# A change to a kernel

A Trainium2 kernel in Tile. Each change is traced through the code before it is run; then its result is given, and at the end why.

## The inputs

From the reference program:

~~~python
D_MODEL = 1024
BATCH = 1
SEQ = 1024
DEPTH = 1
N_HEADS = 8
HEAD_DIM = 64
ATT_WIDTH = N_HEADS * HEAD_DIM
PATTERNS = ((128, 1), (512, 4), (2048, 16))
SSM_GROUPS = 16
SSM_GROUP_CH = 16
SSM_WIDTH = SSM_GROUPS * SSM_GROUP_CH
SSM_STATE = 64
D_FF = 2048
CONV_W = 3
IN_WIDTH = 3 * ATT_WIDTH + SSM_WIDTH + 2 * D_MODEL
EPS = 1e-6
NEG_INF = -1e30
kernel_name = "gated_dilated_attn_s5_hybrid_block"
_drawn_inputs = setup_inputs
def setup_inputs(seed: int = 0) -> dict:
    key = jax.random.key(seed)
    ks = jax.random.split(key, 32)
    f32 = jnp.float32
    L, D, G, N, C = DEPTH, D_MODEL, SSM_GROUPS, SSM_STATE, SSM_GROUP_CH
    nrm = lambda k, shape, sc: jax.random.normal(k, shape, f32) * sc
    inp = {}
    inp["x"] = nrm(ks[0], (BATCH, SEQ, D), 1.0)
    inp["c"] = nrm(ks[1], (BATCH, D), 1.0)
    inp["w_ada"] = nrm(ks[2], (L, D, 6 * D), 0.5 * D ** -0.5)
    inp["b_ada"] = nrm(ks[3], (L, 6 * D), 0.02)
    inp["g_mix"] = 1.0 + nrm(ks[4], (L, D), 0.02)
    inp["w_in"] = nrm(ks[5], (L, D, IN_WIDTH), D ** -0.5)
    inp["b_gate"] = nrm(ks[6], (L, 2 * D), 0.02)
    inp["a_re"] = -0.5 + nrm(ks[7], (L, G, N), 0.01)
    inp["a_im"] = jnp.pi * jnp.arange(N, dtype=f32)[None, None, :] + nrm(ks[8], (L, G, N), 0.01)
    inp["log_dt"] = jax.random.uniform(ks[9], (L, G), f32, math.log(1e-3), math.log(1e-1))
    inp["b_re"] = nrm(ks[10], (L, G, N, C), (2 * C) ** -0.5)
    inp["b_im"] = nrm(ks[11], (L, G, N, C), (2 * C) ** -0.5)
    inp["c_re"] = nrm(ks[12], (L, G, C, N), (2 * N) ** -0.5)
    inp["c_im"] = nrm(ks[13], (L, G, C, N), (2 * N) ** -0.5)
    inp["d_skip"] = nrm(ks[14], (L, SSM_WIDTH), 1.0)
    inp["w_glu"] = nrm(ks[15], (L, SSM_WIDTH, SSM_WIDTH), SSM_WIDTH ** -0.5)
    inp["b_glu"] = nrm(ks[16], (L, SSM_WIDTH), 0.02)
    inp["w_proj_att"] = nrm(ks[17], (L, ATT_WIDTH, D), ATT_WIDTH ** -0.5)
    inp["w_proj_ssm"] = nrm(ks[18], (L, SSM_WIDTH, D), SSM_WIDTH ** -0.5)
    inp["w_out"] = nrm(ks[19], (L, D, D), D ** -0.5)
    inp["g_ffn"] = 1.0 + nrm(ks[20], (L, D), 0.02)
    inp["w_up"] = nrm(ks[21], (L, D, 2 * D_FF), D ** -0.5)
    inp["w_conv"] = nrm(ks[22], (L, CONV_W, D_FF), CONV_W ** -0.5)
    inp["b_conv"] = nrm(ks[23], (L, D_FF), 0.02)
    inp["w_down"] = nrm(ks[24], (L, D_FF, D), D_FF ** -0.5)
    inp["g_final"] = 1.0 + nrm(ks[25], (D,), 0.02)
    return inp
def setup_inputs(seed=0):
    import zlib
    import numpy as np
    out = dict(_drawn_inputs(seed))
    spreads = {}
    factors = {'b_ada': 3.139,
     'g_mix': 8.0,
     'b_gate': 8.0,
     'a_re': 64.0,
     'a_im': 64.0,
     'log_dt': 64.0,
     'b_re': 64.0,
     'b_im': 64.0,
     'c_re': 64.0,
     'c_im': 64.0,
     'b_glu': 30.879,
     'g_ffn': 8.0,
     'b_conv': 23.106,
     'g_final': 7.808}
    for name, (base, spread) in spreads.items():
        noise = np.random.default_rng([zlib.crc32(name.encode()), seed]).standard_normal(out[name].shape)
        drawn = base * np.exp(spread * noise) if base else spread * noise
        out[name] = __import__('jax').numpy.asarray(drawn.astype(out[name].dtype))
    for name, factor in factors.items():
        out[name] = (out[name] * factor).astype(out[name].dtype)
    return out
~~~

## The kernel

This version passes the check below. Parts that the changes do not touch are left out, as marked.

~~~python
import math
from contextlib import ExitStack
import numpy as np
import concourse.bass as bass
import concourse.tile as tile
from concourse import mybir
from concourse.masks import make_identity
F32 = mybir.dt.float32
R32 = mybir.dt.float32r
AF = mybir.ActivationFunctionType
OP = mybir.AluOpType
PSUM = bass.MemoryType.PSUM
P = 128
D = 1024
S = 1024
KT = D // P
HF = 512
NH = 8
HD = 64
G = 16
NS = 64
C = 16
T = 8
J = S // T
DFF = 2048
FT = DFF // P
EPS = 1e-6
BIG = 1e30
C_BADA, C_GMIX, C_GFFN, C_GFIN, C_BGATE, C_BGLU, C_BCONV, C_WCONV = 0, 48, 56, 64, 72, 88, 90, 106
NCOL = 154
TWO_PI = 2.0 * math.pi
# ... lines 32 to 34 left out
MAGIC = 1.5 * 2.0 ** 23
PI_IN = 3.1415925
class Weights:
    def __init__(self, b, items):
        self.b, self.items = b, items
        self.raw, self.done, self.nl, self.ns = {}, {}, 0, 0
        self.deep = False
        self.wide = len(items)
    def _load_to(self, n):
# ... lines 44 to 50 stand in the diff
            b.nc.sync.dma_start(t[:, :cols], ap)
            self.raw[self.nl] = t
            self.nl += 1
    def _split_to(self, n):
        b, nc = self.b, self.b.nc
        while self.ns < min(n, len(self.items)):
# ... lines 57 to 70 stand in the diff
    def get(self, i):
        self._split_to(i + 1)
        return self.done.pop(i)
    def prefetch(self, n):
        self._split_to(n)
class Builder:
    def __init__(self, tc, I, O):
        self.tc, self.nc, self.I, self.O = tc, tc.nc, I, O
        self.clock = 0.0
        self.bg = []
    def unit(self, us):
        self.clock += us
        for t in list(self.bg):
            while t in self.bg and t[1] <= self.clock:
                try:
                    t[1] = self.clock + next(t[0])
                except StopIteration:
# ... lines 88 to 100 stand in the diff
        return self.pgA.tile(shape, dt, name=name, tag="A")
    def B(self, shape, dt, name="pgB"):
        return self.pgB.tile(shape, dt, name=name, tag="B")
    def tp(self, dt=F32, shape=None):
        return self.tpp.tile(shape or [P, HF], dt, name="tp", tag="tp")
    def mm3(self, ps, wh, wl, xh, xl, first, last):
        nc = self.nc
        nc.tensor.matmul(ps, wh, xh, start=first, stop=False)
        nc.tensor.matmul(ps, wh, xl, start=False, stop=False)
        nc.tensor.matmul(ps, wl, xh, start=False, stop=last)
    def group(self, ps, w, kt, X, hf, c0=0):
        for k in range(kt):
            xh, xl = X(k, hf)
            self.mm3(ps, w[:, 0, c0 + k * P:c0 + (k + 1) * P], w[:, 1, c0 + k * P:c0 + (k + 1) * P],
                     xh, xl, k == 0, k == kt - 1)
            yield 0.65
    def run(self, gen):
        for us in gen:
            self.unit(us)
def body(tc, I, O, dbg=None):
    b = Builder(tc, I, O)
    nc = tc.nc
    with ExitStack() as ctx:
        ctx.enter_context(tc.manual_schedule())
        cst = ctx.enter_context(tc.tile_pool(name="cst", bufs=1))
        b.whl = ctx.enter_context(tc.tile_pool(name="whl", bufs=2))
        b.pgA = ctx.enter_context(tc.tile_pool(name="pgA", bufs=17))
        b.pgB = ctx.enter_context(tc.tile_pool(name="pgB", bufs=6))
        b.raw = ctx.enter_context(tc.tile_pool(name="raw", bufs=1))
        b.psum = ctx.enter_context(tc.tile_pool(name="psum", bufs=1, space=PSUM))
        b.dram = ctx.enter_context(tc.tile_pool(name="dram", bufs=1, space=bass.MemoryType.DRAM))
# ... lines 132 to 140 stand in the diff
        pg1 = p1.enter_context(tc.tile_pool(name="pg1", bufs=1))
        b.tpp = p1.enter_context(tc.tile_pool(name="tp1", bufs=2))
        xs = []
        for k in range(KT):
            xt = b.B([P, S], F32, "xk") if k < 6 else pg1.tile([P, S], F32, name=f"x{k}")
            nc.sync.dma_start(xt, I["xT"][k])
            xs.append(xt)
        items = []
        for p in range(4):
            items += [(I["wq"][p], 1024), (I["wk"][p], 1024)]
# ... lines 151 to 159 stand in the diff
        for m in range(FT):
            items += [(I["wup"][m], 1024), (I["wup"][FT + m], 1024)]
        i_dn = len(items)
        for _ in range(2):
# ... lines 164 to 170 stand in the diff
        nc.vector.memset(b.nones, -1.0)
        b.epsc = cst.tile([P, 1], F32, name="epsc")
        nc.vector.memset(b.epsc, EPS)
        mod = cst.tile([P, 48], F32, name="mod")
# ... lines 175 to 184 stand in the diff
            t = b.A([P, 2, D], F32, "ada")
            wa = I["wada"]
            nc.sync.dma_start(t, bass.AP(tensor=wa.tensor, offset=wa.offset + k * P * D,
                                         ap=[[D, P], [D * D, 2], [1, D]]))
            adas.append(t)
        def load_wv(i):
            t = b.raw.tile([P, 1024], F32, name="wraw", tag="wraw") if i % 2 else \
                pg1.tile([P, 1024], F32, name="wvx", tag="wvx")
            nc.sync.dma_start(t, I["wv"][i])
            wvr.append(t)
# ... lines 195 to 199 left out
        nps = [b.ps("mm") for _ in range(2)]
# ... lines 201 to 217 left out
        def split_wv(i):
            raw = wvr[i]
# ... lines 220 to 226 left out
        for hf in range(2):
# ... lines 228 to 231 left out
        vps = [b.ps(t) for t in ("mm", "mm", "s", "s", "t", "t", "o", "o")]
# ... lines 233 to 251 left out
        p2 = ExitStack()
        pS = p2.enter_context(tc.tile_pool(name="pS", bufs=1))
        b.tpp = p2.enter_context(tc.tile_pool(name="tp2", bufs=2))
        V = [b.A([P, 8, 2, P], R32, "V") for _ in range(4)]
        W.prefetch(1)
        for t in range(0, 8, 2):
            for p in range(4):
                for e in range(2):
                    src = vps[t + e].rearrange("p (h d) -> p h d", h=8)[:, 2 * p:2 * p + 2]
                    nc.scalar.activation(V[p][:, t + e, :, 0:HD], src, AF.Copy)
                for e in range(2):
                    src = vps[t + e].rearrange("p (h d) -> p h d", h=8)[:, 2 * p:2 * p + 2]
# ... lines 264 to 266 left out
        iw = 0
        QK = {}
        def gen_qk(p):
# ... lines 270 to 277 left out
                ps = b.ps("mm")
# ... lines 279 to 288 left out
            for hf in range(2):
                ps = b.ps("mm")
                yield from b.group(ps, w, KT, U, hf)
                hs = slice(hf * HF, (hf + 1) * HF)
                nc.scalar.activation(kh[0:64, 0, hs], ps[0:64], AF.Copy)
                nc.scalar.activation(kh[64:128, 1, hs], ps[64:128], AF.Copy)
# ... lines 295 to 298 left out
        usd = [b.dram.tile([P, T, J], F32, name=f"usd{q}") for q in range(2)]
        def gen_us():
            for m in range(2):
                i = iw + 8 + m
                w = W.get(i)
                W.prefetch(i + 2)
                ur = b.B([P, T, J], F32, "usr")
                for hf in range(2):
# ... lines 307 to 313 stand in the diff
        b.spawn(s5_coefficients(nc, spar, pw, ff, AA, b.tp()[:, :96].rearrange("p (i g) -> p i g", g=8)))
        b.run(gen_qk(0))
        b.drain()
        Oat = []
        def gen_fill():
            for p in range(1, 4):
                yield from gen_qk(p)
            yield from gen_us()
            yield from gen_3a()
        iw3 = 10
        Tm = []
        def Oa(k, hf):
            return Oat[k][:, 0, hf * HF:(hf + 1) * HF], Oat[k][:, 1, hf * HF:(hf + 1) * HF]
        def gen_3a():
            for m in range(KT):
                i = iw3 + 2 * m
                wg = W.get(i)
                W.prefetch(i + 2)
# ... lines 332 to 334 left out
                for hf in range(2):
                    hs = slice(hf * HF, (hf + 1) * HF)
                    ps = b.ps("mm")
                    yield from b.group(ps, wg, KT, U, hf)
                    nc.scalar.activation(tm[:, hs], ps, AF.Sigmoid, bias=cols[:, C_BGATE + m:C_BGATE + m + 1])
                if m == 0:
                    yield None
                wp = W.get(i + 1)
                W.prefetch(i + 3)
                for hf in range(2):
                    hs = slice(hf * HF, (hf + 1) * HF)
                    ps = b.ps("s")
                    yield from b.group(ps, wp, 4, Oa, hf)
                    nc.vector.tensor_mul(tm[:, hs], ps, tm[:, hs])
        fill = gen_fill()
        attention(b, V, QK, Oat, pS, ident, mcol, fill)
        p2.close()
        if dbg == "att":
            for p in range(4):
                for q in range(2):
                    nc.sync.dma_start(O["dbg"][p, q], Oat[p][:, q].bitcast(F32))
            return
# ... lines 357 to 417 stand in the diff
        Tm.clear()
        if dbg == "merged":
            for m in range(KT):
                for q in range(2):
                    nc.sync.dma_start(O["dbg"][m, q], merged[m][:, q].bitcast(F32))
            nc.sync.dma_start(O["mod"], mod)
            return
# ... lines 425 to 454 stand in the diff
                if k < KT:
                    if u2[k] is None:
                        u2[k] = b.A([P, 2, S], R32, "u2")
                    ts[k] = b.tp()
                    mod_a(nc, u2[k][:, 0, hs], h[k][:, hs], ts[k], gs2[:, k:k + 1], acc[:, hs], mod[:, 24 + k:25 + k])
                if k > 0:
                    mod_b(nc, u2[k - 1][:, 0, hs], u2[k - 1][:, 1, hs], ts[k - 1], mod[:, 23 + k:24 + k])
                yield 1.3 if hf else 3.0
        for hf in range(2):
            for m in range(KT):
# ... lines 465 to 476 stand in the diff
            return u2[k][:, 0, hf * HF:(hf + 1) * HF], u2[k][:, 1, hf * HF:(hf + 1) * HF]
        def conv_gate(m, hf, pa, pv):
            wc = [cols[:, C_WCONV + j * FT + m:C_WCONV + j * FT + m + 1] for j in range(3)]
            bc = cols[:, C_BCONV + m:C_BCONV + m + 1]
            c0 = b.tp()
            nc.scalar.activation(c0, pa, AF.Identity, bias=bc, scale=wc[0])
            e = edge[:, m % 4]
            if hf == 0:
                nc.scalar.activation(e, pa[:, HF - 2:HF], AF.Copy)
            for j in (1, 2):
                nc.vector.scalar_tensor_tensor(c0[:, j:], pa[:, :HF - j], wc[j], c0[:, j:], op0=OP.mult, op1=OP.add)
                if hf == 1:
                    nc.vector.scalar_tensor_tensor(c0[:, :j], e[:, 2 - j:], wc[j], c0[:, :j], op0=OP.mult, op1=OP.add)
            nc.scalar.activation(c0, c0, AF.Silu)
            nc.vector.tensor_mul(f[m // 2][:, m % 2, hf * HF:(hf + 1) * HF], pv, c0)
        def up(m, hf, wa, wv_):
            pa = b.ps("mm")
            b.run(b.group(pa, wa, KT, X2, hf))
            pv = b.ps("s")
            b.run(b.group(pv, wv_, KT, X2, hf))
            conv_gate(m, hf, pa, pv)
        f += [b.A([P, 2, S], F32, "f")]
        ws = [W.get(i_up), W.get(i_up + 1)]
        W.prefetch(i_up + 4)
        up(0, 0, *ws)
        ws += [W.get(i_up + 2), W.get(i_up + 3)]
# ... lines 503 to 508 stand in the diff
                f.append(b.A([P, 2, S], F32, "f"))
            wa = W.get(i)
            wv_ = W.get(i + 1)
            W.prefetch(i + 3)
            for hf in range(2):
                up(m, hf, wa, wv_)
# ... lines 515 to 556 stand in the diff
    nc.scalar.activation(r, ps, AF.Abs_reciprocal_sqrt, bias=b.epsc, scale=-1.0 / D)
    t = b.tp()
    nc.scalar.activation(t, r, AF.Square, scale=math.sqrt(0.5 / D))
    nc.vector.scalar_tensor_tensor(t, ps, -EPS * D, t, op0=OP.add, op1=OP.mult)
    nc.vector.scalar_tensor_tensor(r, t, 1.5, r, op0=OP.add, op1=OP.mult)
def mod_a(nc, hi, x, t, gs, r, sh):
    nc.vector.scalar_tensor_tensor(t, x, gs, r, op0=OP.mult, op1=OP.mult)
# ... lines 564 to 569 stand in the diff
def cmul(nc, orr, oi, ar, ai, br, bi, t0, t1):
    v = nc.vector
    v.tensor_mul(t0, ar, br)
    v.tensor_mul(t1, ai, bi)
    v.tensor_sub(orr, t0, t1)
    v.tensor_mul(t0, ar, bi)
    v.tensor_mul(t1, ai, br)
    v.tensor_add(oi, t0, t1)
def s5_coefficients(nc, spar, pw, ff, AA, sc):
    v, a = nc.vector, nc.scalar
    lr, li, ld = spar[:, 0], spar[:, 1], spar[:, 2]
    s = [sc[:, i] for i in range(12)]
    dt, mag, ang, kk, rr, sn, cn, t0, t1, den, nr, hh = s
    yield 3.0
    a.activation(dt, ld, AF.Exp)
# ... lines 585 to 594 left out
    a.activation(hh, rr, AF.Sin, scale=0.5)
# ... lines 596 to 617 left out
    for n in (1, 2, 4):
        t0, t1 = sc[:, 0:n], sc[:, 4:4 + n]
        bc = [pw[:, i, n:n + 1].to_broadcast([P, n, 8]) for i in range(2)]
# ... lines 621 to 629 left out
def attention(b, V, QK, Oat, pS, ident, mcol, fill):
# ... lines 631 to 659 left out
        ps = b.ps("s")
# ... lines 661 to 684 left out
    def transpose(step, g):
# ... lines 686 to 690 left out
        last = jj == j
        src = [2 * jj * P, o1 + 2 * jj * P]
# ... lines 693 to 701 left out
    def pv(g):
# ... lines 703 to 708 left out
        last = jj == j
# ... lines 710 to 731 left out
    for g in range(-lead, nb):
# ... lines 733 to 740 left out
        while fills < want:
            us = next(fill)
# ... lines 743 to 747 left out
        if g >= 0:
            pv(g)
    while fills < 10 ** 9:
        us = next(fill)
        if us is None:
            break
        b.unit(us)
class S5:
# ... lines 756 to 770 stand in the diff
        fb = [ff[:, i, :, None].to_broadcast([P, 8, C]) for i in range(2)]
        t = b.tp()
        t0 = t[:, 0:128].rearrange("p (g c) -> p g c", g=8)
        t1 = t[:, 128:256].rearrange("p (g c) -> p g c", g=8)
        cmul(nc, bb[:, 0], bb[:, 1], fb[0], fb[1], bc[:, 0], bc[:, 1], t0, t1)
        yd = [b.dram.tile([P, 8, J], F32, name=f"yd{q}") for q in range(2)]
        yield 1.5
        for q in range(2):
            gs = slice(4 * q, 4 * q + 4)
            U8 = b.B([P, 8, J], F32, "U8")
# ... lines 781 to 787 stand in the diff
                g2 = slice(4 * q + 2 * e, 4 * q + 2 * e + 2)
                pv = [pw[:, i].rearrange("p t g -> p g t")[:, g2, :, None].to_broadcast([P, 2, 9, C]) for i in range(2)]
                cv = [bc[:, 2 + i, g2, None, :].to_broadcast([P, 2, 9, C]) for i in range(2)]
                tv = [tt[:, i, :288].rearrange("p (g t c) -> p g t c", g=2, t=9) for i in range(2)]
                vo = [Vt[:, i, 2 * e:2 * e + 2].rearrange("p g t c -> p (g t c)") for i in range(2)]
                v.tensor_mul(tv[0], cv[0], pv[0])
                v.tensor_mul(tv[1], cv[1], pv[1])
                v.tensor_sub(vo[0], tt[:, 0, :288], tt[:, 1, :288])
                yield 1.5
                v.tensor_mul(tv[0], cv[0], pv[1])
                v.tensor_mul(tv[1], cv[1], pv[0])
                v.scalar_tensor_tensor(vo[1], tt[:, 0, :288], -1.0, tt[:, 1, :288], op0=OP.mult, op1=OP.subtract)
                yield 1.5
            W1T = b.B([P, 2, 4, T, C], F32, "W1T")
            pb = [pw[:, i].rearrange("p t g -> p g t")[:, gs, 0:T, None].to_broadcast([P, 4, T, C]) for i in range(2)]
            bv = [bb[:, i, gs, None, :].to_broadcast([P, 4, T, C]) for i in range(2)]
            tw = [tt[:, i].rearrange("p (g t c) -> p g t c", g=4, t=T) for i in range(2)]
# ... lines 805 to 819 left out
            L = b.B([P, 2, 4, J], F32, "L")
            for ri in range(2):
                lps = b.ps("t")
                for g in range(4):
                    for e in range(2):
                        nc.tensor.matmul(lps[64 * e:64 * e + 64, g * J:(g + 1) * J], W1[:, ri, g, 64 * e:64 * e + 64],
                                         U8[:, 2 * g + e], start=True, stop=True)
                nc.scalar.activation(L[:, ri].rearrange("p g j -> p (g j)"), lps, AF.Copy)
                yield 0.5
            Hs = b.C([C, 8, T, C], F32, "Hs")
            for hh in range(2):
                hps = b.ps("t")
                for n in range(4):
                    g = 2 * n + hh
                    rows = slice(64 * (g % 2), 64 * (g % 2) + 64)
                    for ri in range(2):
                        nc.tensor.matmul(hps[0:C, n * P:(n + 1) * P], bb[rows, ri, 4 * q + g // 2],
                                         Vt[rows, ri, g // 2, 0:T].rearrange("p t c -> p (t c)"),
                                         start=ri == 0, stop=ri == 1)
                nc.scalar.activation(Hs[:, hh::2].rearrange("p g t c -> p g (t c)"), hps[0:C].rearrange("p (g x) -> p g x", g=4),
                                     AF.Copy)
                yield 0.5
            v.tensor_add(Hs[:, :, 0], Hs[:, :, 0], dg[:, 8 * q:8 * q + 8])
            TP = b.B([P, 8, P], F32, "TP")
# ... lines 844 to 851 stand in the diff
            for l, j0, cnt in sweep:
                d = 1 << l
                dst = L[:, :, :, j0::2 * d][:, :, :, :cnt]
                src = L[:, :, :, j0 - d::2 * d][:, :, :, :cnt]
                ta = tt[:, 0, :8 * cnt].rearrange("p (r g j) -> p r g j", r=2, g=4)
                tb = tt[:, 1, :8 * cnt].rearrange("p (r g j) -> p r g j", r=2, g=4)
                are = AA[:, 0, l, gs, None].to_broadcast([P, 4, cnt])
                v.tensor_mul(ta, src, AA[:, 0, l, None, gs, None].to_broadcast([P, 2, 4, cnt]))
                v.tensor_mul(tb[:, 0], src[:, 1], AA[:, 2, l, gs, None].to_broadcast([P, 4, cnt]))
# ... lines 861 to 867 stand in the diff
                yps = b.ps("t")
                for n in range(4):
                    g = 2 * n + hh
                    rows = slice(64 * (g % 2), 64 * (g % 2) + 64)
                    nc.tensor.matmul(yps[:, n * J:(n + 1) * J], TP[:, g], U8[:, g], start=True, stop=False)
                    for ri in range(2):
                        nc.tensor.matmul(yps[:, n * J + 1:(n + 1) * J],
                                         Vt[rows, ri, g // 2, 1:T + 1].rearrange("p t c -> p (t c)"),
# ... lines 876 to 902 stand in the diff
        for m in range(2):
            pg = b.B if m == 0 else b.C
            oh = pg([P, S], R32, "zsh")
            ol = pg([P, S], R32, "zsl")
            for hf in range(2):
                ps = b.ps("mm")
                b.run(b.group(ps, w, 2, X, hf, c0=m * 256))
                sg = b.tp()
                nc.scalar.activation(sg, ps, AF.Sigmoid, bias=self.cols[:, C_BGLU + m:C_BGLU + m + 1])
                s3 = sg.rearrange("p (j t) -> p j t", t=T)
                nc.vector.tensor_mul(s3, s3, self.z[m][0].rearrange("p t j -> p j t")[:, hf * 64:(hf + 1) * 64])
                hs = slice(hf * HF, (hf + 1) * HF)
                nc.scalar.activation(oh[:, hs], sg, AF.Copy)
                nc.vector.tensor_sub(ol[:, hs], sg, oh[:, hs].bitcast(F32))
            self.zs[m, 0], self.zs[m, 1] = oh, ol
# ... lines 918 to 922 left out
def bias_table():
    p = np.arange(P)[:, None]
    d = p - np.arange(S)[None] + (S - P)
    mult = (d <= 128).astype(np.int64) + ((d % 4 == 0) & (d <= 512)) + ((d % 16 == 0) & (d <= 2048))
# ... lines 927 to 932 left out
def layout(x, c, w_ada, b_ada, g_mix, w_in, b_gate, a_re, a_im, log_dt, b_re, b_im, c_re, c_im, d_skip,
           w_glu, b_glu, w_proj_att, w_proj_ssm, w_out, g_ffn, w_up, w_conv, b_conv, w_down, g_final):
    A = np.ascontiguousarray
# ... lines 936 to 956 left out
    ld = np.broadcast_to(log_dt[0][:, None], (G, NS))
# ... lines 958 to 960 left out
    a["sbc"] = A(np.stack([sb(b_re[0]), sb(b_im[0]), sc(c_re[0]), sc(c_im[0])], axis=1))
# ... lines 962 to 964 left out
def kernel(**inputs):
# ... lines 966 to 969 left out
    I = {k: nc.dram_tensor("in_" + k, v.shape, mybir.dt.from_np(v.dtype), kind="ExternalInput").ap()
         for k, v in arrays.items()}
    O = {"outT": nc.dram_tensor("outT", (KT, P, S), F32, kind="ExternalOutput").ap()}
# ... lines 973 to 977 left out
~~~

## The check

Each version is built for the chip and then run in the instruction-level simulator with its race detector on. The run must end, and the outputs must be finite and agree with the reference within bounds. A version can fail by a data race, a semaphore race, a deadlock, NaN or inf, wrong values, a read of memory that it has not written, or a refusal by the build. The simulator fills memory that was never written with NaN and refuses most reads of bytes that still belong to an earlier tile. Tile gives a tile its slot at its first write; tiles of one tag take their slots in the order in which the code first writes them, while other ready work may be reordered; a deadlock over slots is found when the kernel is built.

## Change 1, to the kernel above

~~~diff
--- before.py
+++ after.py
@@ -44,7 +44,9 @@
         b = self.b
         while self.nl < min(n, len(self.items)):
             ap, cols = self.items[self.nl]
-            if self.deep and self.nl % 2:
+            if cols <= 256:
+                t = b.wsm.tile([P, 256], F32, name="wrsm", tag="wrsm")
+            elif self.deep and self.nl % 2:
                 t = b.E([P, 1024], F32, "wraw2")
             else:
                 t = b.raw.tile([P, 1024], F32, name="wraw", tag="wraw")
@@ -57,14 +59,15 @@
             self._load_to(self.ns + 1)
             cols = self.items[self.ns][1]
             raw = self.raw.pop(self.ns)
-            if cols <= 256:
+            if cols <= 256 and self.ns < self.small - 2:
                 w = b.wsm.tile([P, 2, 256], R32, name="wsm", tag="wsm")
-            elif self.deep and (self.ns % 3 == 2 or self.wide + 2 <= self.ns < self.wide + 4):
+            elif self.ns >= self.small and ((self.ns - self.small) % 3 == 0 or self.wide + 2 <= self.ns < self.wide + 4):
                 w = b.A([P, 2, 1024], R32, "whA")
             else:
                 w = b.whl.tile([P, 2, 1024], R32, name="whl", tag="whl")
             nc.scalar.activation(w[:, 0, :cols], raw[:, :cols], AF.Copy)
-            nc.gpsimd.tensor_sub(w[:, 1, :cols], raw[:, :cols], w[:, 0, :cols].bitcast(F32))
+            lo = nc.vector if self.small + 1 < self.ns < self.small + KT + 1 else nc.gpsimd
+            lo.tensor_sub(w[:, 1, :cols], raw[:, :cols], w[:, 0, :cols].bitcast(F32))
             self.done[self.ns] = w
             self.ns += 1
             self._load_to(self.ns + (2 if self.deep else 1))
@@ -88,13 +91,14 @@
                     self.bg.remove(t)
     def spawn(self, gen, delay=0.0):
         self.bg.append([gen, self.clock + delay])
-    def drain(self):
-        while self.bg:
-            for t in list(self.bg):
-                try:
-                    next(t[0])
-                except StopIteration:
-                    self.bg.remove(t)
+    def drain(self, *gens):
+        for t in list(self.bg):
+            if not gens or t[0] in gens:
+                for _ in t[0]:
+                    pass
+                self.bg.remove(t)
+        if self.bg and not gens:
+            self.drain()
     def ps(self, tag):
         return self.psum.tile([P, HF], F32, name="ps_" + tag, tag=tag, bufs={"mm": 2, "s": 2, "t": 2, "o": 2}[tag])
     def A(self, shape, dt, name="pgA"):
@@ -132,9 +136,8 @@
         cols = cst.tile([P, NCOL], F32, name="cols")
         nc.sync.dma_start(cols, I["cols"])
         b.cols = cols
-        cpage = b.A([P, 2, 1024], F32, "cpage")
-        crow = I["c"]
-        nc.sync.dma_start(cpage[:, 0], bass.AP(tensor=crow.tensor, offset=crow.offset, ap=[[0, P], [1, D]]))
+        cpage = b.A([P, 2, D], F32, "cpage")
+        load_c(b, cpage[:, 0])
         spar = cst.tile([P, 3, 8], F32, name="spar")
         nc.sync.dma_start(spar, I["spar"])
         p1 = ExitStack()
@@ -151,9 +154,10 @@
         items += [(I["wus"][m], 1024) for m in range(2)]
         for m in range(KT):
             items += [(I["wga"][m], 1024), (I["wpa"][m], 512)]
-        items += [(I["wglu"], 512)]
-        for m in range(KT):
-            items += [(I["wgs"][m], 1024), (I["wps"][m], 256)]
+        merge_order = "g0 g1 g2 glu p0 g3 p1 g4 p2 g5 p3 g6 p4 g7 p5 p6 p7".split()
+        for it in merge_order:
+            m = int(it[1]) if it != "glu" else 0
+            items += [{"g": (I["wgs"][m], 1024), "p": (I["wps"][m], 256)}[it[0]] if it != "glu" else (I["wglu"], 512)]
         i_out = len(items)
         items += [(I["wout"][m], 1024) for _ in range(2) for m in range(KT)]
         i_up = len(items)
@@ -164,7 +168,7 @@
             for m in range(KT):
                 items += [(I["wdn"][m][:, :1024], 1024), (I["wdn"][m][:, 1024:], 1024)]
         W = Weights(b, items)
-        W.wide = i_up
+        W.wide, W.small = i_up, i_out
         ident = cst.tile([P, P], F32, name="ident")
         make_identity(nc, ident)
         b.nones = cst.tile([P, P], F32, name="nones")
@@ -175,10 +179,7 @@
         gs1 = cst.tile([P, KT], F32, name="gs1")
         gs2 = cst.tile([P, KT], F32, name="gs2")
         mcol = cst.tile([P, 16, 4], F32, name="mcol")
-        sig = cpage[:, 1]
-        nc.scalar.activation(sig, cpage[:, 0], AF.Sigmoid)
-        nc.vector.tensor_mul(sig, sig, cpage[:, 0])
-        csil = sig
+        csil = silu_of(b, cpage)
         rr = pg1.tile([P, S], F32, name="rr")
         adas, wvr = [], []
         def load_ada(k):
@@ -307,7 +308,7 @@
                     ps = b.ps("mm")
                     yield from b.group(ps, w, KT, U, hf)
                     nc.scalar.activation(ur[:, :, hf * 64:(hf + 1) * 64], ps.rearrange("p (j t) -> p t j", t=T), AF.Copy)
-                nc.gpsimd.dma_start(usd[m], ur)
+                nc.scalar.dma_start(usd[m], ur)
         pw = cst.tile([P, 2, 9, 8], F32, name="pw")
         ff = cst.tile([P, 2, 8], F32, name="ff")
         AA = cst.tile([P, 3, 7, 8], F32, name="AA")
@@ -357,61 +358,109 @@
         p3 = ExitStack()
         pC = p3.enter_context(tc.tile_pool(name="pC", bufs=3))
         pC1 = p3.enter_context(tc.tile_pool(name="pC1", bufs=1))
-        b.tpp = p3.enter_context(tc.tile_pool(name="tp3", bufs=3))
+        b.tpp = p3.enter_context(tc.tile_pool(name="tp3", bufs=2))
         b.wsm = p3.enter_context(tc.tile_pool(name="wsm", bufs=1))
         b.C = lambda shape, dt, name: pC.tile(shape, dt, name=name, tag="C")
         zs = {}
         s5 = S5(b, I, pw, ff, AA, ident, usd, pC1, zs, cols)
         b.spawn(s5.chain())
         b.run(fill)
-        b.drain()
         Oat = None
         iw = iw3 + 2 * KT
-        w = W.get(iw)
-        W.prefetch(iw + 2)
-        s5.glu(w)
-        iw += 1
-        cs = b.B([P, 2, 512], F32, "cs")
-        csl = cs.rearrange("p a b -> p (a b)")
-        nc.sync.dma_start(csl, bass.AP(tensor=crow.tensor, offset=crow.offset, ap=[[0, P], [1, D]]))
-        for hf in range(2):
-            t = b.tp()
-            nc.scalar.activation(t, cs[:, hf], AF.Sigmoid)
-            nc.vector.tensor_mul(cs[:, hf], cs[:, hf], t)
-        def ada_tiles(js):
-            for j in js:
-                a = b.B([P, D], F32, "adaB")
-                nc.sync.dma_start(a, I["wada"][j * P:(j + 1) * P])
-                ada_dot(nc, mod, j, a, csl)
-        order = list(range(16, 24)) + list(range(32, 40)) + list(range(24, 32)) + list(range(40, 48))
-        merged = []
-        for m in range(KT):
-            i = iw + 2 * m
-            wg = W.get(i)
-            W.prefetch(i + 3)
-            mt = b.A([P, 2, S], R32, "merged")
-            sgs = []
+        h = []
+        def load_h(m):
+            ht = b.B([P, S], F32, "h") if m < 6 else b.E([P, S], F32, "h")
+            nc.sync.dma_start(ht, I["xT"][m])
+            h.append(ht)
+        merged, sgs = [], {}
+        def gate_ssm(m, wg):
+            if m % 2 == 0:
+                page = b.A([P, 2, S], F32, "sg")
+                sgs[m], sgs[m + 1] = page[:, 0], page[:, 1]
+            sig = sgs[m]
             for hf in range(2):
                 ps = b.ps("mm")
                 b.run(b.group(ps, wg, KT, U, hf))
-                sg = b.tp()
-                nc.scalar.activation(sg, ps, AF.Sigmoid, bias=cols[:, C_BGATE + KT + m:C_BGATE + KT + m + 1])
-                sgs.append(sg)
-            wp = W.get(i + 1)
-            W.prefetch(i + 3)
+                nc.scalar.activation(sig[:, hf * HF:(hf + 1) * HF], ps, AF.Sigmoid,
+                                     bias=cols[:, C_BGATE + KT + m:C_BGATE + KT + m + 1])
+        def Z(k, hf):
+            return zs[k, 0][:, hf * HF:(hf + 1) * HF], zs[k, 1][:, hf * HF:(hf + 1) * HF]
+        def proj_ssm(m, wp):
+            mt = b.A([P, 2, S], R32, "merged")
+            merged.append(mt)
+            sig = sgs.pop(m)
             for hf in range(2):
                 hs = slice(hf * HF, (hf + 1) * HF)
                 ps = b.ps("s")
-                b.run(b.group(ps, wp, 2, lambda k, h: (zs[k, 0][:, h * HF:(h + 1) * HF], zs[k, 1][:, h * HF:(h + 1) * HF]), hf))
-                sg = sgs[hf]
-                nc.vector.tensor_mul(sg, ps, sg)
-                nc.vector.tensor_add(sg, sg, Tm[m // 2][:, m % 2, hs])
-                nc.scalar.activation(mt[:, 0, hs], sg, AF.Copy)
-                nc.gpsimd.tensor_sub(mt[:, 1, hs], sg, mt[:, 0, hs].bitcast(F32))
-            merged.append(mt)
-            ada_tiles(order[4 * m:4 * m + 4])
-        nc.vector.tensor_add(mod[:, 16:48], mod[:, 16:48], cols[:, C_BADA + 16:C_BADA + 48])
+                b.run(b.group(ps, wp, 2, Z, hf))
+                t = sig[:, hs]
+                nc.vector.tensor_mul(t, ps, t)
+                nc.vector.tensor_add(t, t, Tm[m // 2][:, m % 2, hs])
+                nc.scalar.activation(mt[:, 0, hs], t, AF.Copy)
+                nc.gpsimd.tensor_sub(mt[:, 1, hs], t, mt[:, 0, hs].bitcast(F32))
+        def gen_ada():
+            order = list(range(16, 24)) + list(range(32, 40))
+            ld = []
+            for n in range(len(order) + 2):
+                if n < len(order):
+                    ld.append(b.B([P, D], F32, "adaB"))
+                    nc.scalar.dma_start(ld[n], I["wada"][order[n] * P:(order[n] + 1) * P])
+                yield 1.6
+                if n >= 2:
+                    ada_dot(nc, mod, order[n - 2], ld[n - 2], csl)
+                yield 1.6
+        for n, it in enumerate(merge_order):
+            w = W.get(iw + n)
+            if it == "glu":
+                b.drain()
+                W.prefetch(iw + n + 2)
+                s5.glu(w)
+                W.prefetch(iw + n + 3)
+                cs = b.B([P, 2, HF], F32, "cs")
+                csl = cs.rearrange("p a b -> p (a b)")
+                load_c(b, csl)
+                for hf in range(2):
+                    t = b.tp()
+                    nc.scalar.activation(t, cs[:, hf], AF.Sigmoid)
+                    nc.vector.tensor_mul(cs[:, hf], cs[:, hf], t)
+                b.spawn(gen_ada())
+            elif it[0] == "g":
+                nx = [k for k in range(n + 1, len(merge_order)) if merge_order[k][0] == "g"]
+                W.prefetch(iw + (nx[0] + 1 if nx else n + 3))
+                gate_ssm(int(it[1]), w)
+            else:
+                if n == len(merge_order) - 2:
+                    b.drain()
+                    load_h(0)
+                    load_h(1)
+                W.prefetch(iw + n + {3: 4, 2: 3, 1: 3}.get(len(merge_order) - n, 2))
+                proj_ssm(int(it[1]), w)
+                W.prefetch(iw + n + 2)
+        b.drain()
+        def add_bias(j0, j1):
+            nc.vector.tensor_add(mod[:, j0:j1], mod[:, j0:j1], cols[:, C_BADA + j0:C_BADA + j1])
+        add_bias(16, 24)
+        add_bias(32, 40)
         nc.vector.scalar_tensor_tensor(gs2, mod[:, 32:40], 1.0, cols[:, C_GFFN:C_GFFN + KT], op0=OP.add, op1=OP.mult)
+        def gen_ada2(j0, pace):
+            page = b.A([P, 2, D], F32, "cpage")
+            load_c(b, page[:, 0])
+            yield 6.0
+            c2 = silu_of(b, page)
+            ld = []
+            for n in range(6):
+                if n < 4:
+                    ld.append(b.A([P, 2, D], F32, "ada2"))
+                    wa = I["wada"]
+                    nc.sync.dma_start(ld[n], bass.AP(tensor=wa.tensor, offset=wa.offset + (j0 + 2 * n) * P * D,
+                                                     ap=[[D, P], [P * D, 2], [1, D]]))
+                if n >= 2:
+                    for q in range(2):
+                        ada_dot(nc, mod, j0 + 2 * (n - 2) + q, ld[n - 2][:, q], c2)
+                        yield pace / 2
+                else:
+                    yield pace
+            add_bias(j0, j0 + 8)
         p3.close()
         zs.clear()
         u.clear()
@@ -425,30 +474,30 @@
         p5 = ctx.enter_context(tc.tile_pool(name="p5", bufs=4))
         b.tpp = ctx.enter_context(tc.tile_pool(name="tp5", bufs=4))
         b.E = lambda shape, dt, name: p5.tile(shape, dt, name=name, tag="E")
-        h = []
-        def load_h(m):
-            ht = b.B([P, S], F32, "h") if m < 6 else b.E([P, S], F32, "h")
-            nc.sync.dma_start(ht, I["xT"][m])
-            h.append(ht)
-        load_h(0)
         acc = b.E([P, S], F32, "acc2")
         W.deep = True
         u2 = [None] * KT
         def M(k, hf):
             return merged[k][:, 0, hf * HF:(hf + 1) * HF], merged[k][:, 1, hf * HF:(hf + 1) * HF]
+        last = {}
+        ga2 = gen_ada2(24, 4.5)
+        b.spawn(ga2)
         def residual(ps, m, hf, gate):
             hs = slice(hf * HF, (hf + 1) * HF)
             nc.vector.scalar_tensor_tensor(h[m][:, hs], ps, mod[:, gate + m:gate + m + 1], h[m][:, hs],
                                            op0=OP.mult, op1=OP.add)
             if m == 0:
                 nc.scalar.activation(acc[:, hs], h[m][:, hs], AF.Square)
-            else:
+            elif m < KT - 1:
                 sq = b.tp()
                 nc.scalar.activation(sq, h[m][:, hs], AF.Square)
                 nc.gpsimd.tensor_add(acc[:, hs], sq, acc[:, hs])
+            else:
+                last[hf] = b.tp()
+                nc.scalar.activation(last[hf], h[m][:, hs], AF.Square)
         def gen_u2(hf):
             hs = slice(hf * HF, (hf + 1) * HF)
-            rms_of(b, acc[:, hs])
+            rms_of(b, acc[:, hs], last[hf])
             yield 0.5
             ts = {}
             for k in range(KT + 1):
@@ -465,12 +514,13 @@
                 i = i_out + hf * KT + m
                 w = W.get(i)
                 W.prefetch(i + 2)
-                if hf == 0 and m + 1 < KT:
-                    load_h(m + 1)
+                if hf == 0 and m + 2 < KT:
+                    load_h(m + 2)
                 ps = b.ps("mm" if m % 2 else "s")
                 b.run(b.group(ps, w, KT, M, hf))
                 residual(ps, m, hf, 16)
-            b.spawn(gen_u2(hf), 4.0)
+            b.drain(ga2)
+            b.spawn(gen_u2(hf), 4.0 if hf else 7.5)
         f = []
         edge = cst.tile([P, 4, 2], F32, name="edge")
         def X2(k, hf):
@@ -503,6 +553,7 @@
         up(1, 0, *ws[2:])
         for m in range(2):
             up(m, 1, ws[2 * m], ws[2 * m + 1])
+        b.spawn(gen_ada2(40, 12.0), 12.0)
         for m in range(2, FT):
             i = i_up + 2 * m
             if m % 2 == 0:
@@ -515,42 +566,58 @@
             W.prefetch(i + 4)
         b.drain()
         u2 = None
+        fs = {}
+        def split_f(hf, k):
+            if k % 2 == 0:
+                fs[hf, k // 2] = b.A([P, 2, 2, HF], R32, "fs")
+            d = fs[hf, k // 2][:, k % 2]
+            src = f[k // 2][:, k % 2, hf * HF:(hf + 1) * HF]
+            nc.scalar.activation(d[:, 0], src, AF.Copy)
+            nc.vector.tensor_sub(d[:, 1], src, d[:, 0].bitcast(F32))
+        for k in range(3):
+            split_f(0, k)
         for hf in range(2):
-            hs = slice(hf * HF, (hf + 1) * HF)
-            fs = []
-            for k in range(FT):
-                if k % 2 == 0:
-                    fs.append(b.A([P, 2, 2, HF], R32, "fs"))
-                d = fs[k // 2][:, k % 2]
-                nc.scalar.activation(d[:, 0], f[k // 2][:, k % 2, hs], AF.Copy)
-                nc.vector.tensor_sub(d[:, 1], f[k // 2][:, k % 2, hs], d[:, 0].bitcast(F32))
             for m in range(KT):
                 ps = b.ps("mm" if m % 2 else "s")
                 for q in range(2):
                     i = i_dn + hf * 2 * KT + 2 * m + q
                     w = W.get(i)
                     W.prefetch(i + 2)
-                    for k in range(8):
-                        d = fs[4 * q + k // 2][:, k % 2]
-                        b.mm3(ps, w[:, 0, k * P:(k + 1) * P], w[:, 1, k * P:(k + 1) * P], d[:, 0], d[:, 1],
-                              q == 0 and k == 0, q == 1 and k == 7)
+                    for k in range(8 * q, 8 * q + 8):
+                        if hf == 0 and m == 0 and k + 3 < FT:
+                            split_f(0, k + 3)
+                        if hf == 0 and m == KT - 1 and k >= 2:
+                            split_f(1, k - 2)
+                        d = fs[hf, k // 2][:, k % 2]
+                        kk = (k % 8) * P
+                        b.mm3(ps, w[:, 0, kk:kk + P], w[:, 1, kk:kk + P], d[:, 0], d[:, 1], k == 0, k == FT - 1)
                         b.unit(0.65)
+                if hf == 0 and m == KT - 1:
+                    split_f(1, FT - 2)
+                    split_f(1, FT - 1)
                 residual(ps, m, hf, 40)
-            b.spawn(final(b, h, acc, hf, cols, O))
+                if m < KT - 1:
+                    hs = slice(hf * HF, (hf + 1) * HF)
+                    nc.scalar.activation(h[m][:, hs], h[m][:, hs], AF.Copy, scale=cols[:, C_GFIN + m:C_GFIN + m + 1])
+            b.spawn(final(b, h, acc, last[hf], hf, cols, O), 3.0)
         b.drain()
-def final(b, h, acc, hf, cols, O):
+def final(b, h, acc, last, hf, cols, O):
     nc = b.nc
     hs = slice(hf * HF, (hf + 1) * HF)
-    rms_of(b, acc[:, hs])
+    rms_of(b, acc[:, hs], last)
     yield 0.5
-    for m in range(KT):
-        nc.vector.scalar_tensor_tensor(h[m][:, hs], h[m][:, hs], cols[:, C_GFIN + m:C_GFIN + m + 1], acc[:, hs],
-                                       op0=OP.mult, op1=OP.mult)
+    for m in (7, 0, 1, 2, 3, 4, 5, 6):
+        if m == KT - 1:
+            nc.vector.scalar_tensor_tensor(h[m][:, hs], h[m][:, hs], cols[:, C_GFIN + m:C_GFIN + m + 1], acc[:, hs],
+                                           op0=OP.mult, op1=OP.mult)
+        else:
+            (nc.gpsimd if m % 3 == 0 else nc.vector).tensor_mul(h[m][:, hs], h[m][:, hs], acc[:, hs])
         nc.sync.dma_start(O["outT"][m][:, hs], h[m][:, hs])
         yield 0.5
-def rms_of(b, acc):
+def rms_of(b, acc, last):
     ps = b.ps("o")
-    b.nc.tensor.matmul(ps, b.nones, acc, start=True, stop=True)
+    b.nc.tensor.matmul(ps, b.nones, acc, start=True, stop=False)
+    b.nc.tensor.matmul(ps, b.nones, last, start=False, stop=True)
     rsqrt_of(b, acc, ps)
 def rsqrt_of(b, r, ps):
     nc = b.nc
@@ -564,6 +631,13 @@
     nc.scalar.activation(hi, t, AF.Identity, bias=sh)
 def mod_b(nc, hi, lo, t, sh):
     nc.vector.scalar_tensor_tensor(lo, t, sh, hi.bitcast(F32), op0=OP.add, op1=OP.subtract)
+def load_c(b, t):
+    c = b.I["c"]
+    b.nc.sync.dma_start(t, bass.AP(tensor=c.tensor, offset=c.offset, ap=[[0, P], [1, D]]))
+def silu_of(b, page):
+    b.nc.scalar.activation(page[:, 1], page[:, 0], AF.Sigmoid)
+    b.nc.vector.tensor_mul(page[:, 1], page[:, 1], page[:, 0])
+    return page[:, 1]
 def ada_dot(nc, mod, j, a, csil):
     nc.vector.tensor_tensor_reduce(out=a, in0=a, in1=csil, op0=OP.mult, op1=OP.add, scale=1.0, scalar=0.0,
                                    accum_out=mod[:, j:j + 1])
@@ -756,15 +830,15 @@
     def __init__(self, b, I, pw, ff, AA, ident, usd, pool, zs, cols):
         self.b, self.I, self.pw, self.ff, self.AA, self.ident, self.usd = b, I, pw, ff, AA, ident, usd
         self.pool, self.zs, self.cols = pool, zs, cols
-        self.z = {}
+        self.z, self.yd = {}, {}
     def chain(self):
         b, nc, I = self.b, self.b.nc, self.I
         v = nc.vector
         pw, ff, AA = self.pw, self.ff, self.AA
         bc = self.pool.tile([P, 4, 8, C], F32, name="bcraw")
-        nc.gpsimd.dma_start(bc, I["sbc"])
+        nc.scalar.dma_start(bc, I["sbc"])
         dsk = self.pool.tile([C, G], F32, name="dsk")
-        nc.gpsimd.dma_start(dsk, I["dsk"])
+        nc.scalar.dma_start(dsk, I["dsk"])
         bb = self.pool.tile([P, 2, 8, C], F32, name="bb")
         dg = self.pool.tile([C, G, C], F32, name="dg")
         v.tensor_mul(dg, self.ident[0:C, None, 0:C].to_broadcast([C, G, C]), dsk[:, :, None].to_broadcast([C, G, C]))
@@ -781,7 +855,9 @@
             for t in range(T):
                 src = self.usd[q][:, t].rearrange("(g c) j -> c g j", c=C)
                 bl = T - 1 - t
-                nc.gpsimd.dma_start(U8[bl * C:(bl + 1) * C], src)
+                nc.scalar.dma_start(U8[bl * C:(bl + 1) * C], src)
+                if t % 2:
+                    yield 1.5
             Vt = b.A([P, 2, 4, 9, C], F32, "Vt")
             tt = b.C([P, 2, HF], F32, "tt")
             for e in range(2):
@@ -844,8 +920,10 @@
             nc.gpsimd.memset(TP, 0.0)
             for t in range(T):
                 bl = T - 1 - t
-                nc.gpsimd.dma_start(TP[bl * C:(bl + 1) * C, :, t * C:P],
+                nc.scalar.dma_start(TP[bl * C:(bl + 1) * C, :, t * C:P],
                                     Hs[:, :, 0:T - t].rearrange("p g t c -> p g (t c)"))
+                if t % 2:
+                    yield 1.0
             levels = [(l, (1 << (l + 1)) - 1) for l in range(7)]
             sweep = [(l, (2 << l) - 1, J // (2 << l)) for l in range(7)]
             sweep += [(l, (3 << l) - 1, J // (2 << l) - 1) for l in range(5, -1, -1)]
@@ -861,7 +939,7 @@
                 v.tensor_mul(tb[:, 1], src[:, 0], AA[:, 1, l, gs, None].to_broadcast([P, 4, cnt]))
                 v.tensor_add(dst, dst, ta)
                 v.tensor_add(dst, dst, tb)
-                yield 1.3 if cnt > 8 else 0.7
+                yield 1.1 if cnt > 8 else 0.6
             yield 2.0
             Y8 = b.B([P, 8, J], F32, "Y8")
             for hh in range(2):
@@ -876,27 +954,37 @@
                                          L[rows, ri, g // 2, 0:J - 1], start=False, stop=ri == 1)
                 nc.scalar.activation(Y8[:, hh::2], yps.rearrange("p (g j) -> p g j", g=4), AF.Copy)
                 yield 0.5
-            nc.gpsimd.dma_start(yd[q], Y8)
-            yb = b.B([P, T, J], F32, "yb")
-            for g in range(8):
-                nc.gpsimd.dma_start(yb[g * C:(g + 1) * C], yd[q][:, g].rearrange("(t c) j -> c t j", c=C))
-            yield 6.0
-            ybf = yb.rearrange("p t j -> p (t j)")
-            z = b.C([P, T, J], F32, "z")
-            zf = z.rearrange("p t j -> p (t j)")
-            w = b.B([P, S], F32, "gw")
-            v.tensor_mul(w, ybf, ybf)
-            v.tensor_scalar(w, w, 0.044715, 1.0, op0=OP.mult, op1=OP.add)
-            v.tensor_mul(w, w, ybf)
-            nc.scalar.activation(w, w, AF.Sigmoid, scale=2.0 * math.sqrt(2.0 / math.pi))
-            v.tensor_mul(zf, ybf, w)
-            zh = b.B([P, S], R32, "zh")
-            zl = b.B([P, S], R32, "zl")
-            zt = z.rearrange("p t j -> p j t")
-            nc.scalar.activation(zh.rearrange("p (j t) -> p j t", t=T), zt, AF.Copy)
-            v.tensor_sub(zl.rearrange("p (j t) -> p j t", t=T), zt, zh.rearrange("p (j t) -> p j t", t=T).bitcast(F32))
-            self.z[q] = (z, zh, zl)
-            yield 2.0
+            nc.scalar.dma_start(yd[q], Y8)
+            self.yd[q] = yd[q]
+            if q == 0:
+                b.spawn(self.gelu(0), 3.0)
+        yield 3.0
+        yield from self.gelu(1)
+    def gelu(self, q):
+        b, nc = self.b, self.b.nc
+        v = nc.vector
+        yb = b.B([P, T, J], F32, "yb")
+        for g in range(8):
+            nc.scalar.dma_start(yb[g * C:(g + 1) * C], self.yd[q][:, g].rearrange("(t c) j -> c t j", c=C))
+            if g % 2:
+                yield 1.0
+        yield 6.0
+        ybf = yb.rearrange("p t j -> p (t j)")
+        z = b.C([P, T, J], F32, "z")
+        zf = z.rearrange("p t j -> p (t j)")
+        w = b.B([P, S], F32, "gw")
+        v.tensor_mul(w, ybf, ybf)
+        v.tensor_scalar(w, w, 0.044715, 1.0, op0=OP.mult, op1=OP.add)
+        v.tensor_mul(w, w, ybf)
+        nc.scalar.activation(w, w, AF.Sigmoid, scale=2.0 * math.sqrt(2.0 / math.pi))
+        v.tensor_mul(zf, ybf, w)
+        zh = b.B([P, S], R32, "zh")
+        zl = b.B([P, S], R32, "zl")
+        zt = z.rearrange("p t j -> p j t")
+        nc.scalar.activation(zh.rearrange("p (j t) -> p j t", t=T), zt, AF.Copy)
+        v.tensor_sub(zl.rearrange("p (j t) -> p j t", t=T), zt, zh.rearrange("p (j t) -> p j t", t=T).bitcast(F32))
+        self.z[q] = (z, zh, zl)
+        yield 2.0
     def glu(self, w):
         b, nc = self.b, self.b.nc
         X = lambda k, hf: (self.z[k][1][:, hf * HF:(hf + 1) * HF], self.z[k][2][:, hf * HF:(hf + 1) * HF])
~~~

### Trace

1. The hunks in order.
- `_load_to`: items of 256 columns or fewer go to tag `wrsm` in `b.wsm`.
- `_split_to`: `wsm`, `whA` and `whl` are chosen by new rules; the low half moves to VectorE for seven items.
- `drain` takes generators.
- `load_c` and `silu_of` replace inline code.
- `merge_order` reorders the items (17 entries); `W.small = i_out`.
- The `usd`, `sbc`, `dsk`, `U8`, `TP`, `yd`, `yb` DMAs move from GpSimd to `nc.scalar`.
- `tp3` goes from 3 to 2; `sg` pages are in A; `gen_ada` and `gen_ada2` split the modulation; `load_h` is earlier.
- `last[hf]` holds the eighth square; `rms_of` sums two matmuls.
- Down phase: `fs` is split on the fly, `h` pre-scaled, `final` reordered.
- `gelu` becomes its own generator.

2. Is `b.wsm` set before a small item is loaded? The last printed prefetch of `gen_3a` is `W.prefetch(i + 3)` with i = iw3+14. It splits index iw (g0) and loads iw+1 (g1). The first small item is iw+4, loaded long after `b.wsm` is assigned. No item after the merge has 256 columns.

3. `whl` has two slots. Offsets from iw: g0 0, g1 1, g2 2, glu 3, p0 4, g3 5, p1 6, g4 7, ..., g7 13, p5 14, p6 15, p7 16, wout 17 on. At n=2, would the prefetch reach g3 and take g2's slot before g2's matmuls? The test is `merge_order[k][0] == "g"`, which "glu" also meets, so nx[0]=3 and only glu is split, into g1's finished slot. n=3: p0 goes to `wsm`; after `s5.glu(w)`, g3 takes g2's slot. n=5: prefetch to 8 puts p1 in `wsm` (p0 done) and g4 in glu's slot. n=7, 9, 11 repeat this.

4. End of the merge. n=13: prefetch(16) splits p5 (`wsm`, p4 done) and p6 (`whl`, g6's slot). n=14: prefetch(18) splits p7 into g7's slot and wout 0 into `whA`. n=16: prefetch(19) splits wout 1 into p6's slot, after `proj_ssm(6)`. Every new tile replaces one whose readers are already issued. p6 and p7 use `whl` through `self.ns < self.small - 2`.

5. A pages, 17, in the merge. u 8, Tm 4, Oat 4, Vt 1 make 17 during 3a. Then Oat is done: sg(0,1), sg(2,3), Vt give 15. Through p0 and p1: 8+4+2+2=16 with Vt gone. After p1, sg(0,1) and Tm[0] end: 13. g4 makes 14, p2 15, p3 16. Recount after p1: 8+3+1+2=14, so g4 15, p2 16, p3 17. After p3: 8+2+1+4=15; g6 16, p4 17. g7 is the last reader of u, so p5 and wout's `whA` have room. The count touches 17 and does not pass it.

6. B pages, 6. The printed part of chain q=1 peaks at U8, L, TP, Y8 = 4. `gelu(0)` holds yb and gw, then zh and zl: zh is first written after `v.tensor_mul(zf, ybf, w)`, the last reader of yb and w. That is 2 at any time, total 6. C: z0, tt, Hs = 3. Lines 805-819 are left out, but the earlier version also carried zh and zl through q=1. In `glu`, zh/zl of both q plus zsh, zsl = 6. Afterwards zsh, zsl, cs and three `adaB` = 6, since `ada_dot` of n-2 precedes load n+1. `b.drain()` at n=15 precedes `load_h(0)` and `load_h(1)`, making 4.

7. `drain`: the chain may spawn `gelu(0)` while being drained. The copied list misses it, but `if self.bg and not gens: self.drain()` catches it, so both `self.z` entries exist before `glu`.

8. `wout`. hf=0: merged 8, whA 1, cpage 1, ada2 3 = 13. hf=1: merged 8, u2 8, whA 1 = 17. `whA` falls on every third item with one item of lead, so only one is live. E: acc2, wraw2, h6, h7 = 4; `load_h(6)` runs at m=4, after `b.E` exists.

9. Are u2 pages and shifts there in time? `b.drain(ga2)` completes mod 24..31 with its bias before `gen_u2(0)`. That generator starts at 7.5, k=0 at 8, and its last `mod_b` comes near 32; hf=1 lasts 8·8·0.65=41.6. So `u2[k]` is set before `up(0, 0)`. `gen_u2(1)` ends near 15, before `up(0, 1)` at 20.8.

10. `tp5`, 4 slots: `last[0]` is read at 7.5, while the first later `sq` comes at about 10.4. Then ts[k-1], ts[k] and sq make 3. In the down phase `final` receives `last[hf]` as a value and starts 3.0 later. `rms_of` opens with `start=True` and closes with `stop=True` in one bank, both operands F32 and both written.

11. The up phase. i_up = small+16: i_up and i_up+1 are `whl`, +2 (18%3==0) and +3 (the `wide` clause) are A. The first two stay live through `up(0, 1)`, the other two through `up(1, 1)`. Then +4 whl, +5 A, +6 whl, +7 whl after `up(2, ...)`: three consecutive items hold one A. `gen_ada2(40, 12.0)` at its fullest (about 54 units, m=4): u2 8, f 3, whA 1, cpage 1, ada2 3 = 16. It ends near 90, in m=6 with f 4, before f grows to 8. mod 40..47 is complete by `b.drain()`.

12. The down phase: i_dn = small+48 is `whA`. f 8, fs 8, whA 1 = 17. At hf=0, m=7, k=2, `split_f(1, 0)` needs a page; fs[0,0] had its last reads at k=0, 1, so it is free. k=4 uses fs[0,1]'s page, and so on to `split_f(1, FT - 2)` with fs[0,7] done. At hf=0, m=0, pages 0..2 precede the loop and k+3 keeps ahead.

13. Values: `residual` takes the Square before `AF.Copy, scale=...` multiplies h by g_final for m<7; `final` multiplies h[7] by it and the others by acc only. Each is scaled once. A `[P,1]` scale is an ordinary ACTIVATE operand; the Trainium skill's ScalarE page gives scale as immediate or per-partition pointer. How the builder treats it with Copy is not shown. `ada2` offset (j0+2n)·P·D with step P·D gives blocks j0+2n and +1, matching `j0 + 2 * (n - 2) + q`.

14. DMAs on `nc.scalar`: none casts, accumulates or is indirect, so the hardware path suffices, as the Trainium skill's DMA page gives those to GpSimd. Does `usd` or `yd` rely on queue order, which by that page does not order a read after an earlier write? Both are DRAM pool tiles, whose write-then-read Tile tracks with semaphores. Descriptors per engine are small.

15. Space: `tp3` gives back 2 KiB and `wrsm` takes 1 KiB. VectorE writing R32 from SBUF operands is also what `mod_b` does.

16. Weighing: no step found a fault. The riskiest new accesses are the A page counts that touch 17, above all fs[1,0] in the down phase, closed by `if hf == 0 and m == KT - 1 and k >= 2`. What remains is the left-out lines and the Copy with a pointer scale. The forecast is that the version passes.

Verdict before the run: it passes the check (chance of passing: 82 in 100).

### Result

The version passed the check.

## Why change 1 passed

A near version deadlocked:

~~~text
DeadlockException: Deadlock detected!
Tile wrsm_4902 (needed by I-4903, InstDMACopy from kernel.py::53) is waiting for a slot of tag 'wrsm' (without tag= or offset=, a tile's tag is its name) of pool 'wsm' (bufs=1); all of that tag's slots are held by wrsm_4812.
Tile merged_4814 (needed by I-4843, InstActivation from kernel.py::378) is waiting for a slot of tag 'A' of pool 'pgA' (bufs=17); all of that tag's slots are held by Tm_3668, Tm_3962, cpage_4493, merged_4251, merged_4320, merged_4378, merged_4533, merged_4625, merged_4720, u_194, u_232, u_267, u_307, u_340, u_376, u_409, u_445.
[cut]
~~~

From that version to this one (the hunks that bear on the fault; 8 others are left out):

~~~diff
--- before.py
+++ after.py
@@ -365,12 +368,15 @@
         Oat = None
         iw = iw3 + 2 * KT
+        h = []
+        def load_h(m):
+            ht = b.B([P, S], F32, "h") if m < 6 else b.E([P, S], F32, "h")
+            nc.sync.dma_start(ht, I["xT"][m])
+            h.append(ht)
         merged, sgs = [], {}
         def gate_ssm(m, wg):
-            if m < KT - 1:
-                merged.append(b.A([P, 2, S], R32, "merged"))
-                sig = merged[m][:, 1].bitcast(F32)
-            else:
-                sig = b.C([P, S], F32, "sig")
-            sgs[m] = sig
+            if m % 2 == 0:
+                page = b.A([P, 2, S], F32, "sg")
+                sgs[m], sgs[m + 1] = page[:, 0], page[:, 1]
+            sig = sgs[m]
             for hf in range(2):
                 ps = b.ps("mm")
@@ -381,13 +387,13 @@
             return zs[k, 0][:, hf * HF:(hf + 1) * HF], zs[k, 1][:, hf * HF:(hf + 1) * HF]
         def proj_ssm(m, wp):
-            if m == KT - 1:
-                merged.append(b.A([P, 2, S], R32, "merged"))
-            mt = merged[m]
+            mt = b.A([P, 2, S], R32, "merged")
+            merged.append(mt)
+            sig = sgs.pop(m)
             for hf in range(2):
                 hs = slice(hf * HF, (hf + 1) * HF)
                 ps = b.ps("s")
                 b.run(b.group(ps, wp, 2, Z, hf))
-                t = b.tp()
-                nc.vector.tensor_mul(t, ps, sgs[m][:, hs])
+                t = sig[:, hs]
+                nc.vector.tensor_mul(t, ps, t)
                 nc.vector.tensor_add(t, t, Tm[m // 2][:, m % 2, hs])
                 nc.scalar.activation(mt[:, 0, hs], t, AF.Copy)
@@ -400,8 +406,8 @@
                     ld.append(b.B([P, D], F32, "adaB"))
                     nc.scalar.dma_start(ld[n], I["wada"][order[n] * P:(order[n] + 1) * P])
-                yield 2.0
+                yield 1.6
                 if n >= 2:
                     ada_dot(nc, mod, order[n - 2], ld[n - 2], csl)
-                yield 2.0
+                yield 1.6
         for n, it in enumerate(merge_order):
             w = W.get(iw + n)
@@ -411,5 +417,11 @@
                 s5.glu(w)
                 W.prefetch(iw + n + 3)
-                csl = silu_c(b)
+                cs = b.B([P, 2, HF], F32, "cs")
+                csl = cs.rearrange("p a b -> p (a b)")
+                load_c(b, csl)
+                for hf in range(2):
+                    t = b.tp()
+                    nc.scalar.activation(t, cs[:, hf], AF.Sigmoid)
+                    nc.vector.tensor_mul(cs[:, hf], cs[:, hf], t)
                 b.spawn(gen_ada())
             elif it[0] == "g":
@@ -618,15 +632,11 @@
 def mod_b(nc, hi, lo, t, sh):
     nc.vector.scalar_tensor_tensor(lo, t, sh, hi.bitcast(F32), op0=OP.add, op1=OP.subtract)
-def load_c(b):
-    page = b.A([P, 2, D], F32, "cpage")
+def load_c(b, t):
     c = b.I["c"]
-    b.nc.sync.dma_start(page[:, 0], bass.AP(tensor=c.tensor, offset=c.offset, ap=[[0, P], [1, D]]))
-    return page
+    b.nc.sync.dma_start(t, bass.AP(tensor=c.tensor, offset=c.offset, ap=[[0, P], [1, D]]))
 def silu_of(b, page):
     b.nc.scalar.activation(page[:, 1], page[:, 0], AF.Sigmoid)
     b.nc.vector.tensor_mul(page[:, 1], page[:, 1], page[:, 0])
     return page[:, 1]
-def silu_c(b):
-    return silu_of(b, load_c(b))
 def ada_dot(nc, mod, j, a, csil):
     nc.vector.tensor_tensor_reduce(out=a, in0=a, in1=csil, op0=OP.mult, op1=OP.add, scale=1.0, scalar=0.0,
~~~

The A pool (17 pages) is full during the merge, as it is in 3a, in `wout` and in the down phase. At `proj_ssm(3)` it holds u 8, Tm 3, sg 2 and merged 4, which is 17. After p3 it falls to 15; g6 and p4 bring it back to 17. That leaves no spare page for the silu of c, and `cs = b.B([P, 2, HF], F32, "cs")` keeps it in B.

The near version wrote `csl = silu_c(b)`, whose `load_c` took an A page. It also took one `merged` page per gate up to g6, before its projection. The message lists u 8, Tm 2, six merged and `cpage_4493`: 17. The seventh merged page, `merged_4814`, is refused at an activation, likely the sigmoid of g6.

No holder can leave first: Tm[2] needs p5, u needs g7, whose matmuls need the two `mm` banks that the waiting sigmoids of g6 still have to read, and the page of c needs the last `ada_dot`, whose load is issued on `nc.scalar` behind those sigmoids. With two `yield 2.0` per trip, `gen_ada` runs 18 × 4.0 = 72 units, while only 41.6 pass from its spawn to g6. The wait on `wrsm_4812` is likely a consequence.

The rule comes from the message: a page waits for a slot until a holder is released. Pairing gates in `sg` and allocating merged in `proj_ssm` also removes early pages. By count in code order, c in A would still make 18 at p3 here (not run). That count alone does not prove a deadlock: the near version makes 18 at g5 (u 8, Tm 3, c 1, merged 6), yet the message shows it got past, likely because the VectorE reads of Tm[1] in p3 do not wait for the sigmoid of g5.

On a chip. No chip run of this version is shown, and a pass in the simulator leaves that open.

The trace in hindsight. The forecast was right. Step 5 decided it, with step 6 placing cs in B. Its first count, "sg(0,1) and Tm[0] end: 13", is false: the value is 8+3+1+2 = 14, and the same step corrects it; p3 and p4 both reach 17. The slot order in steps 3 and 4, 17 in steps 8 and 12, and 16 in step 11 recount correctly. Step 12 is wrong to say "pages 0..2 precede the loop": `split_f(0, k)` for k = 0, 1, 2 fills three blocks, which lie in two pages, fs[0,0] and fs[0,1]; its conclusion stands. Step 6 leans on the left-out S5 lines for the B count. "Descriptors per engine are small" in step 14 was not counted. The pass settles, for build and simulator only, the Copy with a pointer scale and the B count. Step 16 names the down-phase page as riskiest, though the near failure lay in the merge.

To carry over. When a change reorders phases that share one page tag, count the live pages at every first write, including a page held by a background generator until its last read. Check that some holder is released by work issued before the waiting write.
